# A change to a kernel

A Trainium2 kernel in Tile. Each change is traced through the code before it is run; then its result is given, and at the end why.

## The inputs

From the reference program:

~~~python
D_MODEL = 1024
BATCH = 1
SEQ = 1024
DEPTH = 1
GRID_W = 64
CTX_LEN = 256
GLA_HEADS = 4
GLA_DK = D_MODEL // 2
GLA_DV = D_MODEL
GLA_HK = GLA_DK // GLA_HEADS
GLA_HV = GLA_DV // GLA_HEADS
GLA_RANK = 16
GLA_GATE_NORM = 16.0
GLA_CHUNK = 64
CONV_CH = D_MODEL
CONV_K = 3
N_EXPERTS = 16
EC_CAPACITY = 2
D_EXPERT = 2 * D_MODEL
N_MOD = 6
EPS = 1e-6
P_IN = 2 * GLA_DK + 2 * GLA_DV + 2 * GLA_RANK + 3 * CONV_CH + 2 * D_MODEL
kernel_name = "hybrid_gla_shortconv_ecmoe_dit"
_drawn_inputs = setup_inputs
def setup_inputs(seed: int = 0) -> dict:
    key = jax.random.key(seed)
    ks = jax.random.split(key, 21)
    D = D_MODEL
    def nrm(k, shape, s):
        return jax.random.normal(k, shape, jnp.float32) * s
    return {
        "x": nrm(ks[0], (BATCH, SEQ, D), 1.0),
        "c": nrm(ks[1], (BATCH, D), 1.0),
        "ctx": nrm(ks[2], (BATCH, CTX_LEN, D), 1.0),
        "c_ctx": nrm(ks[3], (D,), 1.0),
        "w_ada": nrm(ks[4], (DEPTH, D, N_MOD * D), 0.5 * D ** -0.5),
        "b_ada": nrm(ks[5], (DEPTH, N_MOD * D), 0.01),
        "norm1_g": 1.0 + nrm(ks[6], (DEPTH, D), 0.05),
        "norm2_g": 1.0 + nrm(ks[7], (DEPTH, D), 0.05),
        "w_in": nrm(ks[8], (DEPTH, D, P_IN), D ** -0.5),
        "gla_w_a_up": nrm(ks[9], (DEPTH, 2, GLA_RANK, GLA_DK), GLA_RANK ** -0.5),
        "gla_b_a": nrm(ks[10], (DEPTH, 2, GLA_DK), 0.1),
        "gla_norm_g": 1.0 + nrm(ks[11], (DEPTH, GLA_HV), 0.05),
        "gla_w_o": nrm(ks[12], (DEPTH, GLA_DV, D), GLA_DV ** -0.5),
        "conv_w": nrm(ks[13], (DEPTH, CONV_K, CONV_CH), CONV_K ** -0.5),
        "conv_w_out": nrm(ks[14], (DEPTH, CONV_CH, D), CONV_CH ** -0.5),
        "merge_w_out": nrm(ks[15], (DEPTH, D, D), D ** -0.5),
        "router_w": nrm(ks[16], (DEPTH, D, N_EXPERTS), D ** -0.5),
        "exp_w_gate": nrm(ks[17], (DEPTH, N_EXPERTS, D, D_EXPERT), D ** -0.5),
        "exp_w_up": nrm(ks[18], (DEPTH, N_EXPERTS, D, D_EXPERT), D ** -0.5),
        "exp_w_down": nrm(ks[19], (DEPTH, N_EXPERTS, D_EXPERT, D), D_EXPERT ** -0.5),
        "final_g": 1.0 + nrm(ks[20], (D,), 0.05),
    }
def setup_inputs(seed=0):
    import zlib
    import numpy as np
    out = dict(_drawn_inputs(seed))
    spreads = {}
    factors = {'ctx': 5.584,
     'c_ctx': 8.0,
     'b_ada': 5.036,
     'norm2_g': 4.853,
     'gla_w_a_up': 2.853,
     'gla_b_a': 8.0,
     'gla_norm_g': 8.0}
    for name, (base, spread) in spreads.items():
        noise = np.random.default_rng([zlib.crc32(name.encode()), seed]).standard_normal(out[name].shape)
        drawn = base * np.exp(spread * noise) if base else spread * noise
        out[name] = __import__('jax').numpy.asarray(drawn.astype(out[name].dtype))
    for name, factor in factors.items():
        out[name] = (out[name] * factor).astype(out[name].dtype)
    return out
~~~

## The kernel

This version passes the check below. Parts that the changes do not touch are left out, as marked.

~~~python
from contextlib import ExitStack
import concourse.bass as bass
import concourse.tile as tile
from concourse import mybir
from concourse.masks import make_identity
from concourse._compat import with_exitstack
F32 = mybir.dt.float32
F32R = mybir.dt.float32r
I32 = mybir.dt.int32
U32 = mybir.dt.uint32
U8 = mybir.dt.uint8
BF16 = mybir.dt.bfloat16
AF = mybir.ActivationFunctionType
OP = mybir.AluOpType
AX = mybir.AxisListType
D = 1024
N = 1024
NCTX = 256
KT = 8
H = 4
DK = 128
DV = 256
C = 128
# ... lines 24 to 28 left out
O_Q, O_K, O_V, O_G, O_LR, O_U, O_BG, O_CG, O_RG, O_RC = 0, 512, 1024, 2048, 3072, 3104, 4128, 5152, 6176, 7200
@with_exitstack
def block_kernel(ctx: ExitStack, tc, x, c, cx, c_ctx, w_ada, b_ada, norm1_g, norm2_g, w_in, w_a_up, b_a,
# ... lines 32 to 34 left out
    V, S, G, T = nc.vector, nc.scalar, nc.gpsimd, nc.tensor
    x, cx, out = x[0], cx[0], out[0]
    w_ada, w_in, w_a_up, gla_w_o = w_ada[0], w_in[0], w_a_up[0], gla_w_o[0]
# ... lines 38 to 44 left out
    dram = ctx.enter_context(tc.tile_pool(name="dram", bufs=1, space=bass.MemoryType.DRAM))
    psum = ctx.enter_context(tc.tile_pool(name="psum", bufs=8, space=bass.MemoryType.PSUM))
    const = ctx.enter_context(tc.tile_pool(name="const", bufs=1))
# ... lines 48 to 58 left out
    def ps(name="ps"):
        return psum.tile([128, 512], F32, name=name, tag="ps")
# ... lines 61 to 63 left out
    def mm3(p, a, b, first, last):
        T.matmul(p, a[0], b[0], start=first, stop=False)
        T.matmul(p, a[0], b[1], start=False, stop=False)
        T.matmul(p, a[1], b[0], start=False, stop=last)
    def products(p, ab, w, first, last, again=False):
        seq = [q for a, b in ab for q in ((a[0], b[0]), (a[0], b[1]) if w == 0 else (a[1], b[0]))]
        seq += [(a[1], b[0]) if w == 0 else (a[0], b[1]) for a, b in ab]
        for i, (a, b) in enumerate(seq):
            T.matmul(p, a, b, start=first and i == 0, stop=last and i == len(seq) - 1, skip_group_check=again)
# ... lines 73 to 76 left out
    def drain(gen, n=None):
        i = 0
        while n is None or i < n:
            try:
                next(gen)
            except StopIteration:
                return True
            i += 1
        return False
    class Stream:
        def __init__(self, units, load, halve, ahead_load, ahead_split):
            self.u, self.load, self.halve = units, load, halve
            self.al, self.asp = ahead_load, ahead_split
            self.limit = len(units)
            self.nl = self.ns = self.nu = 0
            self.raw, self.out = {}, {}
        def fill(self, n=None):
            while self.nl < min(self.limit, self.ns + (n or (self.al(self.ns) if callable(self.al) else self.al))):
                self.raw[self.nl] = self.load(self.u[self.nl])
                self.nl += 1
        def get(self, ahead=None):
            i = self.nu
            self.nu += 1
            want = min(self.limit, i + 1 + (self.asp if ahead is None else ahead))
            while self.ns < want:
                self.fill()
                self.out[self.ns] = self.halve(self.u[self.ns], self.raw.pop(self.ns))
# ... lines 104 to 106 left out
    WRAW, WHL = 3, 3
    def w_load(u):
        src, nk, cols, scale = u
        raw = wts.tile([128, 1024], F32, name="wraw", tag="wraw", bufs=WRAW)
        nc.sync.dma_start(raw.rearrange("p (k c) -> p k c", k=nk), src.rearrange("(k p) c -> p k c", p=128))
        return raw
    def w_halve(u, raw):
        src, nk, cols, scale = u
        if scale == "merge":
            hi, lo = X("mwh"), X("mwl")
            return raw
        hi = wts.tile([128, 1024], F32R, name="whi", tag="whi", bufs=WHL)
        lo = wts.tile([128, 1024], F32R, name="wlo", tag="wlo", bufs=WHL)
        if scale == "dve":
            V.tensor_copy(hi, raw)
            V.tensor_sub(lo, raw, hi.bitcast(F32))
        elif scale is None:
            split(hi, lo, raw)
        else:
            for k in range(nk):
                q = slice(k * cols, (k + 1) * cols)
                S.activation(hi[:, q], raw[:, q], AF.Copy, scale=scale(k))
                V.scalar_tensor_tensor(lo[:, q], raw[:, q], scale(k), hi[:, q].bitcast(F32),
                                       op0=OP.mult, op1=OP.subtract)
        return lambda k: (hi[:, k * cols:(k + 1) * cols], lo[:, k * cols:(k + 1) * cols])
    units = []
    def uz(src, scale=None):
        units.append((src, 8, 128, scale))
    def um(src):
        units.append((src[0:512], 4, 256, None))
        units.append((src[512:1024], 4, 256, None))
    for k in range(KT):
        units.append((w_in[k * 128:(k + 1) * 128, O_V:O_V + 1024], 1, 1024, None))
    for h in range(H):
        uz(w_in[:, O_K + h * DK:O_K + (h + 1) * DK])
    for h in range(H):
# ... lines 143 to 145 left out
        for j in range(4):
            b_ = O_RG if h < 2 else O_RC
            j = 4 * (h % 2) + j
            uz(w_in[:, b_ + j * 128:b_ + (j + 1) * 128])
    for j in range(2):
        uz(w_in[:, O_U + j * 128:O_U + (j + 1) * 128])
    BASE = len(units)
    for j in range(8):
        uz(conv_w_out[:, j * 128:(j + 1) * 128])
    for f in range(2):
        for j in range(8):
            uz(gla_w_o[:, j * 128:(j + 1) * 128], lambda k: vcol("gn", k % 2))
    ws = Stream(units, w_load, w_halve, WRAW, 1)
    ws.limit = BASE
    def get_m():
        a, b = ws.get(2), ws.get(2)
# ... lines 162 to 164 left out
    def rstd_of(dst, ssq, n, cols, eng=None):
# ... lines 166 to 169 left out
        eng.tensor_scalar(a, ssq, 1.0 / n, EPS, op0=OP.mult, op1=OP.add)
# ... lines 171 to 173 left out
        eng.tensor_scalar(t, t, -0.5, 1.5, op0=OP.mult, op1=OP.add)
# ... lines 175 to 177 left out
    ones = const.tile([128, 128], F32, name="ones")
    V.memset(ones, 1.0)
# ... lines 180 to 189 left out
    for nm, ap in (("c", c.rearrange("a (r q) -> (a r) q", q=128)), ("cctx", c_ctx.rearrange("(r q) -> r q", q=128)),
                   ("b_ada", b_ada[:, :2 * D].rearrange("a (r q) -> (a r) q", q=128)),
                   ("g1", norm1_g.rearrange("a (r q) -> (a r) q", q=128)),
                   ("g2", norm2_g.rearrange("a (r q) -> (a r) q", q=128)),
                   ("conv", conv_w.rearrange("a w (r q) -> (a w r) q", q=128)),
# ... lines 195 to 201 left out
    T.transpose(vps[:, :128], vrow, ident)
    vec = const.tile([128, 128], F32, name="vec")
    V.tensor_copy(vec, vps[:, :128])
    def vcol(nm, i=0, n=1):
        return vec[:, VO[nm] + i:VO[nm] + i + n]
    cS = const.tile([128, 2, KT], F32, name="cS")
    sg_ = small.tile([128, 2 * KT], F32, name="sg_")
    S.activation(sg_, vec[:, 0:16], AF.Exp, scale=-1.0)
    V.tensor_scalar(sg_, sg_, 1.0, None, op0=OP.add)
    V.reciprocal(sg_, sg_)
    V.tensor_mul(cS.rearrange("p a b -> p (a b)"), sg_, vec[:, 0:16])
    gp, gpool = open_pool("gp", "right")
    gpool.tile([128, 56], F32, name="pad")
    hp, gw = open_pool("gw", "right")
    hpool = gw
    GB = 15
# ... lines 218 to 224 stand in the diff
        return xt
    def load_rows(src, t0, n):
# ... lines 227 to 233 stand in the diff
            rstd_of(rs, ssq, D, 1)
            V.tensor_scalar(xt, xt, rs, None, op0=OP.mult)
    def transposed(xs, k, p, o):
        for t, xt in enumerate(xs):
            T.transpose(p[:, o + t * 128:o + (t + 1) * 128], xt[:, k * 128:(k + 1) * 128], ident)
    def modulated(p, k, cond, hi, lo):
        w = hi.shape[1]
        y = g2("yt")
        g, b = G1[:, k, cond:cond + 1], mod[:, k, cond:cond + 1]
        if k % 2:
            V.tensor_scalar(y[:, :w], p, g, b, op0=OP.mult, op1=OP.add)
# ... lines 245 to 250 stand in the diff
        j = len(pairs)
        t = X("adaw", F32)
        t3 = t.rearrange("p (k c) -> p k c", k=8)
        for b in range(2):
            nc.sync.dma_start(t3[:, :, b * 128:(b + 1) * 128],
                              w_ada[:, b * D + j * 128:b * D + (j + 1) * 128].rearrange("(k p) c -> p k c", p=128))
        pairs.append(t3)
    load_pair()
    lrraw = hpool.tile([128, KT, 32], F32, name="lrraw")
    nc.sync.dma_start(lrraw, w_in[:, O_LR:O_LR + 32].rearrange("(k p) c -> p k c", p=128))
    ws.fill(1)
    load_pair()
    ws.fill(2)
# ... lines 264 to 268 left out
    smask = gpool.tile([128, N + 1], BF16, name="smask")
    G.memset(smask, 1.0)
    G.memset(smask[:, 0:N + 1:C], 0.0)
# ... lines 272 to 274 left out
    mod = const.tile([128, 16, 2], F32, name="mod")
    G1 = const.tile([128, KT, 2], F32, name="G1")
    cS32 = hpool.tile([128, KT, 32], F32, name="cS32")
    G.memset(cS32, 0.0)
    V.tensor_copy(cS32[:, :, 0:2], cS.rearrange("p a k -> p k a"))
    def ada_mm(j):
        p = ps()
# ... lines 282 to 288 stand in the diff
        p = ps()
        for b in range(2):
            T.transpose(p[:, b * 128:(b + 1) * 128], a[:, b * 128:(b + 1) * 128], ident)
        t = small.tile([128, 2, 2], F32, name="adat", tag="adat")
        V.tensor_reduce(t, p[:, :256].rearrange("p (b q c) -> p b c q", b=2, q=4)[:, :, 0:2, :], axis=AX.X, op=OP.add)
        V.tensor_tensor(mod[:, j:16:8, :], t, vec[:, VO["b_ada"] + j:VO["b_ada"] + 16:8, None].to_broadcast([128, 2, 2]),
                        op=OP.add)
        V.tensor_scalar(G1[:, j, :], mod[:, 8 + j, :], 1.0, vcol("g1", j), op0=OP.add, op1=OP.mult)
    def split_lr():
        for t, eng in ((lrh, 0), (lrl, 1)):
            t4 = t.rearrange("p (k a c) -> p k a c", k=8, a=4)
            if eng == 0:
                for k in range(KT):
                    S.copy(t4[:, k], lrraw[:, k, None, :].to_broadcast([128, 4, 32]))
            else:
                h4 = lrh.rearrange("p (k a c) -> p k a c", k=8, a=4)
                for k in range(KT):
                    V.tensor_tensor(t4[:, k], lrraw[:, k, None, :].to_broadcast([128, 4, 32]), h4[:, k].bitcast(F32),
                                    op=OP.subtract)
    hcX = [(q4("hch", F32R), q4("hcl", F32R)) for g in range(2)]
    hcT = [tuple(a[:, (k % 4) * 256:(k % 4 + 1) * 256] for a in hcX[k // 4]) for k in range(KT)]
    def ctx_in(k):
        p = ps()
        transposed(xc, k, p, 0)
        modulated(p[:, :NCTX], k, 1, *hcT[k])
# ... lines 314 to 328 left out
    for j in range(KT):
        if j + 2 < KT:
# ... lines 331 to 333 left out
        if j in (5, 6):
            xl2.append(load_into(war if j == 5 else wah.bitcast(F32), x, j - 1))
        if j >= 4:
            norm_rows(xl[j - 4:j - 3])
        if j + 1 < KT:
            a = ada_mm(j + 1)
        w = ws.get()
        for t in range(2):
            st = (hcT[j][0][:, t * 128:(t + 1) * 128], hcT[j][1][:, t * 128:(t + 1) * 128])
            for hf in range(2):
                wh, wl = w(0)
                mm3(pv[t][hf], st, (wh[:, hf * 512:(hf + 1) * 512], wl[:, hf * 512:(hf + 1) * 512]), j == 0, j == KT - 1)
            if t == 0 and j + 1 < KT:
                ada_cols(j + 1, a)
        mm3(plr[:, :NCTX], (lrh[:, j * 128:(j + 1) * 128], lrl[:, j * 128:(j + 1) * 128]), hcT[j], j == 0, j == KT - 1)
        if j + 1 < KT:
            ctx_in(j + 1)
    def lr_out(p, w, dst):
        S.copy(dst[0:32], p[0:32, :w])
        S.copy(dst[64:96], p[64:96, :w])
        th = g2("lr_t", F32R)
        S.copy(th[32:64, :w], p[32:64, :w])
        V.tensor_sub(dst[32:64], p[32:64, :w], th[32:64, :w].bitcast(F32))
    def low_rank(src, w, dst):
        p = ps()
        for k in range(KT):
            mm3(p[:, :w], (lrh[:, k * 128:(k + 1) * 128], lrl[:, k * 128:(k + 1) * 128]), src(k), k == 0, k == KT - 1)
        lr_out(p, w, dst)
    def decay_mm(lr, d, h, p):
        T.matmul(p, wa[:, d, h * 128:(h + 1) * 128], lr, start=True, stop=True)
    def decay_in(a, m, p, d, h):
        bcol = vcol("b_a", 4 * d + h)
        S.activation(a, p, AF.Abs, bias=bcol)
        V.tensor_scalar(m, p, bcol, 0.0, op0=OP.add, op1=OP.min)
    def after(e):
        o1 = small.tile([128, 1], F32, name="o1", tag="o1")
        V.tensor_scalar(o1, e[:, 0:1], 0.0, 1.0, op0=OP.mult, op1=OP.add)
        return o1
    def scan(out, m, mk, d):
        if d == 0:
            V.tensor_tensor_scan(out, mk, m, 0.0, op0=OP.mult, op1=OP.add)
        else:
            V.tensor_tensor_scan(out[:, ::-1], mk[:, ::-1], m[:, ::-1], 0.0, op0=OP.mult, op1=OP.add)
    lrc = hpool.tile([96, NCTX], F32R, name="lrc")
    SCX = gpool.tile([128, 2, H, DV], F32, name="SCX")
    one_n = ones[:, 0:1].to_broadcast([128, NCTX])
    ea = xl[2:4]
    ema = SCX.rearrange("p d h e -> p d (h e)")
    def ctx_decay():
# ... lines 383 to 393 left out
        for d in range(2):
            S.activation(ea[d], ea[d], AF.Exp, scale=-1.0)
# ... lines 396 to 404 left out
        for d in range(2):
# ... lines 406 to 408 left out
            for h in range(H):
                q = slice(h * 256, (h + 1) * 256)
                S.activation(ea[d][:, q], ea[d][:, q], AF.Exp, scale=-1.0 / 16, bias=bl[:, h:h + 1])
# ... lines 412 to 421 left out
    for t in range(2):
        xl2.append(load_into(xc[t], x, 6 + t))
    hT = [None] * 8
    hX = [(X(f"hTh{q}"), X(f"hTl{q}")) for q in range(4)]
    def hs(k, a, b):
        o = (k % 2) * 1024
        return hX[k // 2][0][:, o + a:o + b], hX[k // 2][1][:, o + a:o + b]
    def latent_half(xs, f):
# ... lines 430 to 436 stand in the diff
    for h in range(H):
        wk = ws.get()
        if h % 2 == 0:
            pks.append(ps())
        pk = pks[h // 2][:, (h % 2) * 256:(h % 2 + 1) * 256]
        for k in range(KT):
            mm3(pk, wk(k), hcT[k], k == 0, k == KT - 1)
        drain(lh, 2)
        norm_rows(xl2[h:h + 1])
    vcx.append(value_out(1, xl[1]))
    def ctx_states():
        for h in range(H):
            pt = ps()
            for d in range(2):
                for t in range(2):
                    T.transpose(pt[:, (2 * d + t) * 128:(2 * d + t + 1) * 128],
                                ea[d][:, h * 256 + t * 128:h * 256 + (t + 1) * 128], ident)
            kd = g2("kdc")
# ... lines 455 to 457 left out
            for d in range(2):
                for t in range(2):
                    T.matmul(pu[:, d * 256:(d + 1) * 256], kd[:, (2 * d + t) * 128:(2 * d + t + 1) * 128], vcx[t][:, h * DV:(h + 1) * DV],
# ... lines 461 to 463 left out
    lrx = gpool.tile([96, N], F32R, name="lrx")
# ... lines 465 to 467 left out
    low_rank(lambda k: hs(k, 0, 512), 512, lrx[:, 0:512])
    drain(cd, 1)
    drain(lh, 2)
    def tokens(p, w, t2):
        for b in range(2):
            t = 2 * t2 + b
            for g in range(2):
                mmw(p[:, b * 256:(b + 1) * 256], [(hs(k, t * 128, (t + 1) * 128), w(k)) for k in range(4 * g, 4 * g + 4)],
                    1, g == 0, g == 1)
    def value_block(wv, vt, t2):
        p = ps()
        tokens(p, wv, t2)
        S.copy(vt[t2 // 2][:, (t2 % 2) * 512:(t2 % 2 + 1) * 512], p)
# ... lines 481 to 487 left out
    low_rank(lambda k: hs(k, 512, 1024), 512, lrx[:, 512:1024])
    drain(cd)
    og_d = dram.tile([8, 128, N], F32, name="og_d")
    sig_d = dram.tile([2, 8, 128, N], F32, name="sig_d")
    MID, LAST = (C // 2 - 1, C // 2), (C - 1, 0)
    def head_decay(h, E, RC, S0):
        am, pp = [], []
        for d in range(2):
# ... lines 496 to 500 left out
            am.append((a, m))
        for d in range(2):
            S.activation(am[d][0], am[d][0], AF.Exp, scale=-1.0)
        o1 = after(am[1][0])
        yield
        for d in range(2):
# ... lines 507 to 509 left out
            scan(a, m, smask[:, d:N + d], d)
            b3 = a.rearrange("p (c s) -> p c s", s=C)
            mid, last = b3[:, :, MID[d]], b3[:, :, LAST[d]]
# ... lines 513 to 521 left out
            V.tensor_tensor(m3, b3, mid[:, :, None].to_broadcast([128, NCH, C]), op=OP.subtract)
            RC.append(r)
            yield
        for d in range(2):
            a, m = am[d]
            r = RC[d]
            S.activation(r, r, AF.Exp, scale=1.0 / 16)
            S.activation(a, m, AF.Exp, scale=1.0 / 16)
            S.activation(m, m, AF.Exp, scale=-1.0 / 16)
            E.append((a, m))
        yield
    def head_start(h, RC, S0):
        for d in range(2):
            r = RC[d]
            s0 = gw.tile([128, DV], F32, name="s0", tag="sf" if d == 0 else "s0b", bufs=4 if d == 0 else 1)
            V.tensor_scalar(s0, SCX[:, d, h, :], r[:, NCH:], None, op0=OP.mult)
            S0.append(s0)
    def head_core(h, E, RC, S0, vtile, o, ssq):
        qin, kin = [E[0][0], E[1][0]], [E[0][1], E[1][1]]
        def decay_keys(d):
            kd = g4("kd")
            c0 = 0 if d == 0 else 1
            kd3, ki3 = kd.rearrange("p (c s) -> p c s", s=C), kin[d].rearrange("p (c s) -> p c s", s=C)
            V.tensor_tensor(kd3[:, c0:c0 + NCH - 1], ki3[:, c0:c0 + NCH - 1],
                            RC[d][:, c0:c0 + NCH - 1, None].to_broadcast([128, NCH - 1, C]), op=OP.mult)
            return kd
        def to_tokens(kd, kt, lo_, hi_):
            p = ps()
            for c_ in range(lo_, hi_):
                T.transpose(p[:, (c_ % 4) * 128:(c_ % 4 + 1) * 128], kd[:, c_ * 128:(c_ + 1) * 128], ident)
            S.copy(kt[:, lo_ * 128:hi_ * 128], p[:, (lo_ % 4) * 128:(lo_ % 4 + hi_ - lo_) * 128])
        def outer(kt, c_, p):
            T.matmul(p, kt[:, c_ * 128:(c_ + 1) * 128], vtile(c_), start=True, stop=True)
        def update(d, c_, p, s_in, s_out):
            V.scalar_tensor_tensor(s_out, s_in, RC[d][:, c_:c_ + 1], p, op0=OP.mult, op1=OP.add)
# ... lines 557 to 564 left out
        SB = [sb_[c_ // 4][:, (c_ % 4) * 256:(c_ % 4 + 1) * 256] for c_ in range(NCH - 1)] + [S0[1]]
        for g in ((7, 6), (5, 4), (3, 2), (1,)):
            p = ps()
            for i, c_ in enumerate(g):
                outer(ktb, c_, p[:, i * 256:(i + 1) * 256])
            for i, c_ in enumerate(g):
                update(1, c_, p[:, i * 256:(i + 1) * 256], SB[c_], SB[c_ - 1])
# ... lines 572 to 578 left out
        def scores(j2):
            pa = ps()
            for d in range(2):
                for j in range(2):
                    c_ = 2 * j2 + j
                    T.matmul(pa[:, (2 * d + j) * 128:(2 * d + j + 1) * 128], kin[d][:, c_ * 128:(c_ + 1) * 128],
                             qin[d][:, c_ * 128:(c_ + 1) * 128], start=True, stop=True)
            for d in range(2):
                V.copy_predicated(AFZ[d], maskf if d == 0 else maskb, pa[:, d * 256:(d + 1) * 256])
            A = gw.tile([128, 256], F32, name="A", tag="A", bufs=2)
            V.tensor_add(A, AFZ[0], AFZ[1])
            return A
        def forward(j2):
            p = ps()
            cs = [c_ for c_ in (2 * j2, 2 * j2 + 1) if c_ < NCH - 1]
            for i, c_ in enumerate(cs):
                outer(ktf, c_, p[:, i * 256:(i + 1) * 256])
            for i, c_ in enumerate(cs):
                sn = gw.tile([128, DV], F32, name="sf", tag="sf", bufs=4)
                update(0, c_, p[:, i * 256:(i + 1) * 256], SF[c_], sn)
                SF.append(sn)
        A = scores(0)
        yield
        forward(0)
        for j2 in range(4):
# ... lines 604 to 606 left out
            for j in range(2):
                c_ = 2 * j2 + j
                pp = p[:, j * 256:(j + 1) * 256]
                T.matmul(pp, A[:, j * 128:(j + 1) * 128], vtile(c_), start=True, stop=False)
                T.matmul(pp, qin[0][:, c_ * 128:(c_ + 1) * 128], SF[c_], start=False, stop=False)
                T.matmul(pp, qin[1][:, c_ * 128:(c_ + 1) * 128], SB[c_], start=False, stop=True)
            oo = o[j2 // 2][:, (j2 % 2) * 512:(j2 % 2 + 1) * 512]
            S.copy(oo, p)
            for j in range(2):
                sq = gw.tile([128, DV], BF16, name="sqo", tag="sqo", bufs=1)
                S.activation(sq, oo[:, j * 256:(j + 1) * 256], AF.Square, accum_out=ssq[:, 2 * j2 + j:2 * j2 + j + 1])
            if j2 < 3:
                forward(j2 + 1)
            A = An
        yield
    def gate_block(which, j, f, w):
        p = ps()
        for i, _ in enumerate(products(p, [(w(k), hs(k, f * 512, (f + 1) * 512)) for k in range(KT)], 0, True, True)):
            if i == 11:
                yield
        sgm = g2("sgm")
        S.activation(sgm, p, AF.Sigmoid)
        nc.gpsimd.dma_start(sig_d[which, j, :, f * 512:(f + 1) * 512], sgm)
        yield
    def gates(h):
        for j in range(4):
            w = ws.get()
            for f in range(2):
                yield from gate_block(0 if h < 2 else 1, 4 * (h % 2) + j, f, w)
    def og_store(h, o, f):
        for j in range(2):
            p = ps()
            for t in range(4):
                T.transpose(p[:, t * 128:(t + 1) * 128], o[f][:, t * 256 + j * 128:t * 256 + (j + 1) * 128], ident)
# ... lines 641 to 646 stand in the diff
        hd = head_decay(h, E, RC, S0)
        if h:
            drain(hd, 1)
            wv = get_m()
            vt = [g4("v0"), None]
        for t2 in range(0 if h else 2, 4):
            if t2 == 2:
                vt[1] = g4("v1")
            value_block(wv, vt, t2)
# ... lines 656 to 661 stand in the diff
            wqk = ws.get()
            for f in range(2):
                p = ps()
                for i, _ in enumerate(products(p, [(wqk(k), hs(k, f * 512, (f + 1) * 512)) for k in range(KT)], 0, True, True)):
                    if h == 0 and b == 1 and i % 6 == 5:
                        drain(cs_, 1)
                for d in range(2):
                    e = E[d][b][:, f * 512:(f + 1) * 512]
# ... lines 670 to 673 left out
        if h == 0:
            drain(cs_)
        head_start(h, RC, S0)
        o = [g4("o0"), g4("o1")]
        ssq = small.tile([128, NCH], F32, name="ssq_o", tag="ssq_o")
        core = head_core(h, E, RC, S0, vtile, o, ssq)
        gt = gates(h)
# ... lines 681 to 686 stand in the diff
        def scale_store(f, h=h, o=o, rs=rs):
            for t in range(4 * f, 4 * f + 4):
                os_ = o[f][:, (t % 4) * 256:(t % 4 + 1) * 256]
# ... lines 690 to 695 stand in the diff
        for f in range(2):
            pu0[i, f] = p = ps()
            mmw(p, [(w(k), hs(k, f * 512, (f + 1) * 512)) for k in range(KT)])
        if late:
            late.pop()()
    close(hp)
    close(gp)
    yp, ypool = open_pool("yp", "right")
    cp, cpool = open_pool("cp", "right")
# ... lines 705 to 762 stand in the diff
    def whole(*raw):
        hi = wts.tile([128, 1024], F32R, name="whi", tag="whi", bufs=WHL)
        lo = wts.tile([128, 1024], F32R, name="wlo", tag="wlo", bufs=WHL)
        w_ = 1024 // len(raw)
        for i, r in enumerate(raw):
            split(hi[:, i * w_:(i + 1) * w_], lo[:, i * w_:(i + 1) * w_], r)
        return part(hi, lo), part(hi, lo, 512)
    raws = {}
    def pair_load(n):
        if n < len(PAIRS) and n not in raws:
            b_, jp = PAIRS[n]
            raws[n] = [w_load((w_in[:, b_ + j * 128:b_ + (j + 1) * 128], 8, 128, None)) for j in (2 * jp, 2 * jp + 1)]
    def weights_side(n, A):
        if n >= len(PAIRS):
            return
        a, b = raws[n]
        A[1, 1], A[1, 2] = whole(a)
        yield
        s_ = cpool.tile([128, 1024], F32, name="s12", tag="s12", bufs=1)
        V.tensor_tensor(s_[:, :512], b[:, :512], b[:, 512:], op=OP.add)
        V.tensor_sub(s_[:, 512:], s_[:, :512], a[:, :512])
        A["s1"], A["s2"] = whole(s_)
        yield
# ... lines 786 to 796 stand in the diff
            hi, lo = TT[n]
# ... lines 798 to 847 stand in the diff
                s_ = t2_("u")
                S.copy(s_, p)
            else:
                V.tensor_tensor(s_, p, s_, op=OP.add)
            us[i, f] = s_
        return finish
    def times(p, s_, o):
        if s_ is not None:
            V.tensor_tensor(s_, p, s_, op=OP.add)
            p = s_
        V.tensor_tensor(o, p, o, op=OP.mult)
    def fin_cg(jp):
        def finish(i, f, p, s_):
# ... lines 861 to 867 stand in the diff
            us[i, f] = cvt
        return finish
    def fin_bg(jp):
        def finish(i, f, p, s_):
            times(p, s_, us[i, f])
            nc.gpsimd.dma_start(cv_d[2 * jp + i, :, f * 512:(f + 1) * 512], us[i, f])
        return finish
    def fin_g(jp):
        ot = {}
        for i, f in ((0, 0), (1, 1), (0, 1), (1, 0)):
            ot[i, f] = t2_("ot")
            nc.gpsimd.dma_start(ot[i, f], og_d[2 * jp + i, :, f * 512:(f + 1) * 512])
        def finish(i, f, p, s_):
# ... lines 881 to 889 stand in the diff
    cvT = [[None, None], [None, None]]
    def cv_load():
        for f in range(2):
            for g in range(2):
                hi, lo = cvT[g][f] = (Y("cvh"), Y("cvl"))
                for k in range(4):
                    t = t2_("cvt")
                    nc.gpsimd.dma_start(t, cv_d[4 * g + k, :, f * 512:(f + 1) * 512])
                    split(hi[:, k * 512:(k + 1) * 512], lo[:, k * 512:(k + 1) * 512], t)
                    yield
    def cv(k, f):
# ... lines 901 to 916 stand in the diff
    ogX = [[None, None], [None, None]]
    def og_load():
        for f in range(2):
            for g in range(2):
                hi, lo = X("ogh"), X("ogl")
                ogX[g][f] = (hi, lo)
                for k in range(4):
                    t = t2_("ogl")
# ... lines 925 to 930 left out
    for j in range(8):
        w = ws.get()
        for f in range(2):
            sgm = t2_("sgl")
            nc.gpsimd.dma_start(sgm, sig_d[1, j, :, f * 512:(f + 1) * 512])
            p = ps()
            mmw(p, [(w(k), cv(k, f)) for k in range(KT)])
            V.tensor_tensor(sgm, p, sgm, op=OP.mult)
# ... lines 939 to 945 stand in the diff
        f, o_ = t // 4, (k % 4) * 512 + (t % 4) * 128
        return mgX[k // 4][f][0][:, o_:o_ + 128], mgX[k // 4][f][1][:, o_:o_ + 128]
    MW = {}
    def merge_weights(nb):
        for kk in range(2):
            hi, lo = X("mwh"), X("mwl")
            MW[nb, kk] = (hi, lo)
            for q in range(2):
                raw = wts.tile([128, 2, 512], F32, name="wraw", tag="wraw", bufs=WRAW)
                r_ = kk * 512 + q * 256
                nc.sync.dma_start(raw, merge_w_out[r_:r_ + 256, nb * 512:(nb + 1) * 512].rearrange("(k p) c -> p k c", p=128))
                V.tensor_tensor(raw, raw, gt1[:, None, nb * 512:(nb + 1) * 512].to_broadcast([128, 2, 512]), op=OP.mult)
                split(hi[:, q * 1024:(q + 1) * 1024], lo[:, q * 1024:(q + 1) * 1024], raw.rearrange("p a b -> p (a b)"))
                yield
    for f in range(2):
        if f == 1:
            nc.gpsimd.dma_start(gt1, mod_d[0:1, :].to_broadcast([128, D]))
            mw0 = merge_weights(0)
        for j in range(8):
            w = ws.get()
            sgm, pt = t2_("sgl"), t2_("pt")
# ... lines 967 to 969 left out
            mmw(p, [(w(k), og(k, f)) for k in range(KT)])
# ... lines 971 to 984 left out
    DOWN = ((0, 0), (0, 1), (0, 2), (1, 0), (1, 1), (1, 2), (0, 3), (1, 3))
    for e in range(NE):
        for nb in range(4):
            for src in (w_gate, w_up):
                for kk in range(2):
                    eunits.append(src[e, kk * 512:(kk + 1) * 512, nb * 512:(nb + 1) * 512])
        for n2, kk in DOWN:
            eunits.append(w_down[e, kk * 512:(kk + 1) * 512, n2 * 512:(n2 + 1) * 512])
# ... lines 993 to 1005 left out
    def e_load(src, raw=None, gate=None):
        if raw is None:
            raw = ring()
        if gate is not None:
            gate[0].tensor_copy(raw[:, 0:1], gate[1])
        nc.sync.dma_start(raw.rearrange("p (k c) -> p k c", k=4), src.rearrange("(k p) c -> p k c", p=128))
        return raw
    def e_halve(u, raw):
        hi, lo = (xpool.tile([128, 2048], F32R, name=n, tag="X", bufs=6) for n in ("ewh", "ewl"))
        if es.ns < 3:
            S.activation(hi, raw, AF.Copy, scale=one_t)
            first.append((hi, lo, raw))
        elif es.ns < 5 or es.ns >= len(eunits) - 2:
            for q in range(4):
                q = slice(q * 512, (q + 1) * 512)
                split(hi[:, q], lo[:, q], raw[:, q])
        else:
            split(hi, lo, raw)
        return lambda k: (hi[:, k * 512:(k + 1) * 512], lo[:, k * 512:(k + 1) * 512])
    es = Stream(eunits, e_load, e_halve, lambda ns: RING + sum(ns <= i for i in SIDE), 2)
    es.limit = len(eunits) - 8
# ... lines 1027 to 1030 left out
    def e_first(*idx, gate=None):
        for i in idx:
            es.raw[i] = e_load(eunits[i], side() if i in SIDE else None, gate)
# ... lines 1034 to 1056 left out
    x1_d = dram.tile([N, D], F32, name="x1_d")
    h2_d = dram.tile([N, D], F32, name="h2_d")
    mrow = mpool.tile([32, 128], F32, name="mrow", tag="x1T", bufs=1)
    nc.gpsimd.dma_start(mrow[0:24], mod_d[1:4, :].rearrange("a (r q) -> (a r) q", q=128))
    nc.gpsimd.dma_start(mrow[24:32], final_g.rearrange("(r q) -> r q", q=128))
    wr = mpool.tile([128, KT, NE], F32, name="wr")
    nc.gpsimd.dma_start(wr, router_w.rearrange("(k p) e -> p k e", p=128))
    xh = [None] * 8
    def x_load(*ts):
        a = ts[0] * 128
        if len(ts) == 2:
            t2 = side().rearrange("p (a c) -> p a c", a=2)
            nc.sync.dma_start(t2, x[a:a + 256, :].rearrange("(a p) c -> p a c", p=128))
            xh[ts[0]], xh[ts[1]] = t2[:, 0], t2[:, 1]
        else:
            xh[ts[0]] = mpool.tile([128, D], F32, name="x1", tag="x1", bufs=1)
            nc.sync.dma_start(xh[ts[0]], x[a:a + 128, :])
    x_load(0, 1)
    x_load(2, 3)
    wr2 = mpool.tile([128, KT, 32], F32, name="wr2")
# ... lines 1077 to 1084 left out
    g2c = rp.tile([128, KT], F32, name="g2c")
    def router_weights():
        p = ps()
        T.transpose(p[:, :32], mrow, ident[:32, :32])
        V.tensor_copy(mc, p[:, :32])
        V.scalar_tensor_tensor(g2c, mc[:, 8:16], 1.0, vcol("g2", 0, 8), op0=OP.add, op1=OP.mult)
        V.tensor_tensor(wr2[:, :, :NE], wr, g2c[:, :, None].to_broadcast([128, KT, NE]), op=OP.mult)
        shb = mpool.tile([128, KT, 128], F32, name="shb", tag="h2", bufs=2)
        V.tensor_copy(shb, mc[:, 0:8, None].to_broadcast([128, KT, 128]))
# ... lines 1094 to 1096 left out
        for k in range(KT):
            T.matmul(p[:, :NE], shb[:, k], wr[:, k], start=(k == 0), stop=(k == KT - 1))
# ... lines 1099 to 1101 left out
    def finish_tile(t, xt):
        nc.gpsimd.dma_start(x1_d[t * 128:(t + 1) * 128, :], xt)
        sq = mpool.tile([128, D], BF16, name="sq2", tag="sq2", bufs=1)
        ssq = small.tile([128, 1], F32, name="ssq2", tag="ssq2")
        S.activation(sq, xt, AF.Square, accum_out=ssq)
        rs = small.tile([128, 1], F32, name="rs2", tag="rs2", bufs=4)
        rstd_of(rs, ssq, D, 1, G)
        yield
        yield
        xT = mpool.tile([128, D], F32, name="x1T", tag="x1T", bufs=1)
        for g in range(2):
            pt = ps()
            for k in range(4):
                kk = 4 * g + k
# ... lines 1116 to 1119 left out
        S.activation(h2, xt, AF.Copy, scale=rs)
# ... lines 1121 to 1133 left out
        V.scalar_tensor_tensor(lg, lg, rs, br, op0=OP.mult, op1=OP.add)
        mx = small.tile([128, 1], F32, name="mx", tag="mx")
        V.tensor_reduce(mx, lg, axis=AX.X, op=OP.max, negate=True)
        sm = small.tile([128, 1], F32, name="sm", tag="sm")
        S.activation(lg, lg, AF.Exp, bias=mx, accum_out=sm)
# ... lines 1139 to 1142 left out
        V.tensor_scalar(af, lg, sm, None, op0=OP.mult)
# ... lines 1144 to 1199 left out
    def step(n=3):
        for g in pend[:]:
            if drain(g, 1):
                pend.remove(g)
        for _ in range(n):
            drain(sg_, 1)
            drain(sa_, 1)
# ... lines 1207 to 1215 left out
        V.tensor_tensor(xx, p, xx, op=OP.add)
# ... lines 1217 to 1243 left out
    V.tensor_reduce(tcol, tmin, axis=AX.X, op=OP.min)
# ... lines 1245 to 1253 left out
    V.tensor_tensor_scan(cum.rearrange(flat), seg, sel.rearrange(flat), 0.0, op0=OP.mult, op1=OP.add)
# ... lines 1255 to 1315 left out
    V.tensor_scalar(one_g, tok[0][3], 0.0, 1.0, op0=OP.mult, op1=OP.add)
    def first_low(i):
        hi, lo, raw = first[i]
        for q in range(4):
            s_ = slice(q * 512, (q + 1) * 512)
# ... lines 1321 to 1344 left out
    def put(gen, *places):
        for where, b in places:
            where[b].append(lambda: drain(gen, 1))
    def hidden(e, nb, st):
        sg = ep.tile([128, 512], F32, name="sge", tag="sge", bufs=2)
# ... lines 1350 to 1359 left out
        hi, lo = (st["hd"][:, i, nb % 2] for i in range(2))
# ... lines 1361 to 1386 left out
        es.limit = len(eunits)
# ... lines 1388 to 1390 left out
    def row_sum(t):
        sq = ep.tile([128, D], BF16, name="sq3", tag="oh", bufs=1)
        S.activation(sq, xs[t], AF.Square, accum_out=ssq[:, t:t + 1])
# ... lines 1394 to 1398 left out
    def last_rows(n2, st):
# ... lines 1400 to 1402 left out
        sq = ep.tile([128, 512], F32, name="sq4", tag="sge", bufs=2)
# ... lines 1404 to 1413 left out
    with tc.manual_schedule(engines={mybir.EngineType.PE, mybir.EngineType.Activation, mybir.EngineType.DVE}):
        for g in range(NE * NB):
            e, b = divmod(g, NB)
            if b == 0:
# ... lines 1418 to 1421 left out
                if e + 1 < NE:
                    put(gather(e + 1), (post, g + 4), (pre, g + 6), (post, g + 7))
                    pre[g + 17].append(lambda e=e: lt.update(ei=expert_in(e + 1)))
                    for w_, b_ in ((pre, 17), (post, 17), (pre, 20), (post, 20)):
                        w_[g + b_].append(lambda: drain(lt["ei"], 1))
# ... lines 1427 to 1438 left out
            else:
                n2, kk = DOWN[b - 16]
# ... lines 1441 to 1463 left out
def kernel(**inputs):
# ... lines 1465 to 1469 left out
    for name in _INS:
        a = _np.ascontiguousarray(inputs[name])
        arrays[f"in_{name}_dram"] = a
        args.append(nc.dram_tensor(f"in_{name}_dram", a.shape, mybir.dt.from_np(a.dtype), kind="ExternalInput").ap())
# ... lines 1474 to 1478 left out
~~~

## The check

Each version is built for the chip and then run in the instruction-level simulator with its race detector on. The run must end, and the outputs must be finite and agree with the reference within bounds. A version can fail by a data race, a semaphore race, a deadlock, NaN or inf, wrong values, a read of memory that it has not written, or a refusal by the build. The simulator fills memory that was never written with NaN and refuses most reads of bytes that still belong to an earlier tile. Tile gives a tile its slot at its first write; tiles of one tag take their slots in the order in which the code first writes them, while other ready work may be reordered; a deadlock over slots is found when the kernel is built.

## Change 1, to the kernel above

~~~diff
--- before.py
+++ after.py
@@ -218,7 +218,7 @@
     def g4(name, dt=F32):
         return gw.tile([128, N], dt, name=name, tag="g4", bufs=GB)
     def g2(name, dt=F32):
-        return gw.tile([128, 512], dt, name=name, tag="g2", bufs=4)
+        return gw.tile([128, 512], dt, name=name, tag="g2", bufs=5)
     q4 = g4
     def load_into(xt, src, t):
         nc.sync.dma_start(xt, src[t * 128:(t + 1) * 128, :])
@@ -227,7 +227,7 @@
         return [load_into(q4("xt"), src, t0 + t) for t in range(n)]
     def norm_rows(xs):
         for xt in xs:
-            sq = gw.tile([128, D], BF16, name="sq", tag="g2", bufs=4)
+            sq = gw.tile([128, D], BF16, name="sq", tag="g2", bufs=5)
             ssq = small.tile([128, 1], F32, name="ssq_h", tag="ssq_h")
             S.activation(sq, xt, AF.Square, accum_out=ssq)
             rs = small.tile([128, 1], F32, name="rs_h", tag="rs_h")
@@ -245,6 +245,8 @@
         else:
             S.activation(y[:, :w], p, AF.Identity, bias=b, scale=g)
         split(hi, lo, y[:, :w])
+        return y
+    y_d = dram.tile([8, 128, N], F32, name="y_d")
     xc = load_rows(cx, 0, 2)
     pairs = []
     def load_pair():
@@ -282,7 +284,7 @@
         for k in range(KT):
             q = 32 * (k % 4)
             T.matmul(p[q:q + 32, :256], cS32[:, k], pairs[j][:, k], start=(k < 4), stop=(k >= 4))
-        a = hpool.tile([128, 256], F32, name="ada", tag="ada", bufs=2)
+        a = hpool.tile([128, 256], F32, name="ada", tag="A", bufs=2)
         V.tensor_copy(a, p[:, :256])
         return a
     def ada_cols(j, a):
@@ -430,7 +432,8 @@
         for k in range(KT):
             p = ps()
             transposed(xs, k, p, 0)
-            modulated(p, k, 0, *hs(k, f * 512, (f + 1) * 512))
+            y = modulated(p, k, 0, *hs(k, f * 512, (f + 1) * 512))
+            nc.gpsimd.dma_start(y_d[k, :, f * 512:(f + 1) * 512], y)
             yield
     lh = latent_half(xl, 0)
     pks = []
@@ -641,6 +644,28 @@
             st = g2("ogs")
             S.copy(st, p)
             nc.gpsimd.dma_start(og_d[2 * h + j, :, f * 512:(f + 1) * 512], st)
+    mod_d = dram.tile([4, D], F32, name="mod_d")
+    def later_modulation():
+        n = 0
+        for i in range(8):
+            acc = g2("acc")
+            c0 = 2 * D + i * 512
+            for k in range(KT):
+                raw = g2("raw2")
+                nc.sync.dma_start(raw, w_ada[k * 128:(k + 1) * 128, c0:c0 + 512])
+                yield
+                if k == 0:
+                    V.tensor_scalar(acc, raw, cS[:, 0, 0:1], None, op0=OP.mult)
+                else:
+                    V.scalar_tensor_tensor(acc, raw, cS[:, 0, k:k + 1], acc, op0=OP.mult, op1=OP.add)
+            brow = g2("brow")[0:1]
+            nc.sync.dma_start(brow, b_ada[:, c0:c0 + 512])
+            yield
+            p = ps()
+            T.matmul(p[0:1, :], ones[:, 0:1], acc, start=True, stop=True)
+            V.tensor_tensor(brow, p[0:1, :], brow, op=OP.add)
+            nc.gpsimd.dma_start(mod_d[i // 2:i // 2 + 1, (i % 2) * 512:(i % 2 + 1) * 512], brow)
+    lm = later_modulation()
     late = []
     for h in range(H):
         E, RC, S0 = [], [], []
@@ -656,6 +681,8 @@
             drain(hd, 1)
             if t2 == 0 and late:
                 late.pop()()
+            if h:
+                drain(lm, 1)
         drain(hd)
         vtile = lambda t: vt[t // 4][:, (t % 4) * 256:(t % 4 + 1) * 256]
         for b in range(2):
@@ -681,6 +708,7 @@
         drain(core, 1)
         while not drain(gt, 1):
             drain(core, 1)
+            drain(lm, 1)
         drain(core)
         rs = small.tile([128, NCH], F32, name="rs_o", tag="rs_o")
         rstd_of(rs, ssq, DV, NCH)
@@ -690,6 +718,7 @@
                 V.tensor_scalar(os_, os_, rs[:, t:t + 1], None, op0=OP.mult)
             og_store(h, o, f)
         late.append(lambda f_=scale_store: (f_(0), f_(1)))
+    drain(lm)
     pu0 = {}
     for i in range(2):
         w = ws.get()
@@ -705,58 +734,35 @@
     def Y(name):
         return ypool.tile([128, 2048], F32R, name=name, tag="Y", bufs=8)
     def t2_(name):
-        return cpool.tile([128, 512], F32, name=name, tag="t2", bufs=11)
-    mod_d = dram.tile([4, D], F32, name="mod_d")
-    onr = cpool.tile([128, 2], F32R, name="onr")
-    V.tensor_copy(onr, ones[:, 0:2])
-    def later_modulation():
-        for i in range(8):
-            acc = t2_("acc")
-            c0 = 2 * D + i * 512
-            for kk in range(4):
-                raw = cpool.tile([128, 2, 512], F32, name="raw2", tag="raw2", bufs=1)
-                nc.gpsimd.dma_start(raw, w_ada[kk * 256:(kk + 1) * 256, c0:c0 + 512].rearrange("(k p) c -> p k c", p=128))
-                for k2 in range(2):
-                    k = 2 * kk + k2
-                    if k == 0:
-                        V.tensor_scalar(acc, raw[:, 0], cS[:, 0, 0:1], None, op0=OP.mult)
-                    else:
-                        V.scalar_tensor_tensor(acc, raw[:, k2], cS[:, 0, k:k + 1], acc, op0=OP.mult, op1=OP.add)
-                yield
-            brow = cpool.tile([1, 512], F32, name="brow", tag="brow", bufs=1)
-            nc.gpsimd.dma_start(brow, b_ada[:, c0:c0 + 512])
-            ph = cpool.tile([128, 2, 512], F32, name="raw2", tag="raw2", bufs=1)
-            p = ps()
-            T.matmul(p[0:1, :], ones[:, 0:1], acc, start=True, stop=True)
-            V.tensor_tensor(brow, p[0:1, :], brow, op=OP.add)
-            nc.gpsimd.dma_start(mod_d[i // 2:i // 2 + 1, (i % 2) * 512:(i % 2 + 1) * 512], brow)
-            yield
-    lm = later_modulation()
+        return cpool.tile([128, 512], F32, name=name, tag="t2", bufs=14)
     cv_d = dram.tile([8, 128, N], F32, name="cv_d")
     og2_d = dram.tile([8, 128, N], F32, name="og2_d")
     TT = {n: (Y(f"t{n}h"), Y(f"t{n}l")) for n in (1, 2, 3)}
     def tokens_split():
+        y = {}
         for k in range(4):
-            y = {}
-            def cut(n, t):
+            for r, c_ in ((0, 1), (0, 0), (1, 1), (1, 0)):
+                y[k, r, c_] = t = t2_("yq")
+                nc.sync.dma_start(t, y_d[4 * r + k, :, c_ * 512:(c_ + 1) * 512])
+            def cut(n, t, k=k):
                 if n == 4:
                     hi, lo = hs(k, 512, 1024)
                 else:
                     hi, lo = (a[:, k * 512:(k + 1) * 512] for a in TT[n])
                 split(hi, lo, t)
-            for r, c_ in ((0, 1), (0, 0), (1, 1), (1, 0)):
-                t = y[r, c_] = t2_("yq")
-                hi, lo = hs(4 * r + k, c_ * 512, (c_ + 1) * 512)
-                V.tensor_tensor(t, hi.bitcast(F32), lo.bitcast(F32), op=OP.add)
-            t1 = t2 = y[0, 0]
-            V.tensor_sub(t1, y[0, 1], y[0, 0])
+            t1, t2, t3, t4 = y[k, 0, 0], y[k, 1, 1], y[k, 0, 1], y[k, 1, 0]
+            V.tensor_sub(t1, t3, t1)
+            V.tensor_sub(t3, t2, t3)
+            V.tensor_sub(t2, t2, t1)
             cut(1, t1)
-            V.tensor_sub(y[0, 1], y[1, 1], y[0, 1])
-            V.tensor_sub(t2, y[1, 1], t1)
             cut(2, t2)
-            cut(3, y[0, 1])
-            V.tensor_sub(y[1, 0], y[1, 0], t2)
-            cut(4, y[1, 0])
+            V.tensor_sub(t4, t4, t2)
+            yield
+            y[k] = (cut, t3, t4)
+        for k in range(4):
+            c_, t3, t4 = y[k]
+            c_(3, t3)
+            c_(4, t4)
             yield
     def part(hi, lo, o=0):
         return lambda k: (hi[:, o + k * 128:o + (k + 1) * 128], lo[:, o + k * 128:o + (k + 1) * 128])
@@ -786,11 +792,11 @@
         V.tensor_sub(b[:, :512], a[:, :512], b[:, :512])
         V.tensor_sub(a[:, 512:], a[:, 512:], s_[:, 512:])
         A["s3"], A["s4"] = whole(b[:, :512], a[:, 512:])
+        pair_load(n + 1)
         yield
         w3 = cpool.tile([128, 2, 512], F32R, name="w3", tag="w3", bufs=1)
         split(w3[:, 0], w3[:, 1], b[:, 512:])
         A[2, 2] = part(w3[:, 0], w3[:, 1])
-        pair_load(n + 1)
         yield
     def tk(n):
         if n in TT:
@@ -798,50 +804,83 @@
             return lambda k: (hi[:, k * 512:(k + 1) * 512], lo[:, k * 512:(k + 1) * 512])
         r, c_ = n
         return lambda k: hs(4 * r + k, c_ * 512, (c_ + 1) * 512)
-    def pair(n, finish, beside):
+    def pair(n, finish, t_first=False):
         A, A_next = ops[n], ops.setdefault(n + 1, {})
         nxt_ = weights_side(n + 1, A_next)
         def prod(p, a, b, first=True):
             mmw(p, [(A[a](k), tk(b)(k)) for k in range(4)], 0, first, True, not first)
-            beside()
-        def snap(p):
-            t = t2_("snap")
+            for f in behind[:]:
+                f()
+            behind.clear()
+        def snap(p, name="snap"):
+            t = t2_(name)
             S.copy(t, p)
             return t
+        def later(f):
+            behind.append(f)
+        def step():
+            later(lambda: drain(nxt_, 1))
+        t = {}
+        def keep(n_, p):
+            later(lambda: t.update({n_: snap(p)}))
         b1, b2, b3 = ps(), ps(), ps()
-        prod(b1, (1, 1), (0, 0))
-        p1 = snap(b1)
-        prod(b2, (1, 2), (1, 0))
-        finish(0, 0, b2, p1)
-        drain(nxt_, 1)
-        prod(b1, "s2", 2, False)
-        u2 = snap(b1)
+        if not t_first:
+            prod(b1, (1, 1), (0, 0))
+            keep("p1", b1)
+            prod(b2, (1, 2), (1, 0))
+            step()
+            later(lambda: finish(0, 0, b2, t["p1"]))
+            prod(b1, "s2", 2, False)
+            keep("u2", b1)
+            prod(b3, "s1", 1)
+            keep("p5", b3)
+            step()
+            prod(b1, "s3", 3, False)
+            keep("u3", b1)
+            prod(b3, "s4", (1, 1), False)
+            step()
+            later(lambda: finish(1, 1, t["u3"], t["p5"]))
+            later(lambda: finish(0, 1, b3, t["u2"]))
+            prod(b1, (2, 2), (0, 1), False)
+            step()
+            later(lambda: finish(1, 0, b1, None))
+            return
+        prod(b1, "s2", 2)
+        keep("p6", b1)
         prod(b3, "s1", 1)
-        p5 = snap(b3)
-        drain(nxt_, 1)
+        keep("p5", b3)
         prod(b1, "s3", 3, False)
-        finish(1, 1, b1, p5)
+        prod(b2, (1, 1), (0, 0))
+        keep("p1", b2)
         prod(b3, "s4", (1, 1), False)
-        finish(0, 1, b3, u2)
-        drain(nxt_, 1)
+        def sums():
+            V.tensor_tensor(t["p5"], t["p5"], t["p1"], op=OP.add)
+            V.tensor_tensor(t["p6"], t["p6"], t["p1"], op=OP.add)
+            V.tensor_tensor(t["p5"], b1, t["p5"], op=OP.add)
+        later(sums)
+        later(lambda: finish(1, 1, t["p5"], None))
+        prod(b2, (1, 2), (1, 0), False)
+        later(lambda: finish(0, 1, b3, t["p6"]))
+        later(lambda: finish(0, 0, b2, None))
         prod(b1, (2, 2), (0, 1), False)
-        finish(1, 0, b1, None)
-        drain(nxt_, 1)
+        later(lambda: finish(1, 0, b1, t["p1"]))
+    behind = []
     PAIRS = [(b_, jp) for jp in range(4) for b_ in (O_U, O_CG, O_BG)][1:] + [(O_G, jp) for jp in range(4)]
     ops = {0: {}}
     pair_load(0)
     us = {}
+    order = tc.manual_schedule(engines={mybir.EngineType.PE, mybir.EngineType.Activation, mybir.EngineType.DVE})
+    order.__enter__()
+    ts = tokens_split()
+    w0 = weights_side(0, ops[0])
+    drain(ts, 4)
+    drain(w0, 1)
     for (i, f), p in pu0.items():
         us[i, f] = t2_("u")
         S.copy(us[i, f], p)
-    ts = tokens_split()
-    w0 = weights_side(0, ops[0])
-    drain(w0, 1)
-    drain(ts, 3)
-    drain(w0, 1)
-    drain(ts, 1)
-    drain(w0)
-    drain(ts)
+        drain(ts, 1)
+        if i or f:
+            drain(w0, 1)
     def fin_u(jp):
         def finish(i, f, p, s_):
             if s_ is None:
@@ -861,7 +900,7 @@
             j, u = 2 * jp + i, us[i, f]
             times(p, s_, u)
             cvt = t2_("cv")
-            V.tensor_scalar(cvt, u, vcol("conv", 8 + j), None, op0=OP.mult)
+            S.activation(cvt, u, AF.Copy, scale=vcol("conv", 8 + j))
             u3, c3 = u.rearrange("p (r w) -> p r w", w=64), cvt.rearrange("p (r w) -> p r w", w=64)
             V.scalar_tensor_tensor(c3[:, :, 1:], u3[:, :, :63], vcol("conv", j), c3[:, :, 1:], op0=OP.mult, op1=OP.add)
             V.scalar_tensor_tensor(c3[:, :, :63], u3[:, :, 1:], vcol("conv", 16 + j), c3[:, :, :63], op0=OP.mult, op1=OP.add)
@@ -881,9 +920,8 @@
             if s_ is not None:
                 V.tensor_tensor(s_, p, s_, op=OP.add)
                 p = s_
-            sg = t2_("sgg")
-            S.activation(sg, p, AF.Sigmoid)
-            V.tensor_tensor(sg, p, sg, op=OP.mult)
+            sg = s_ if s_ is not None else t2_("sgg")
+            S.activation(sg, p, AF.Silu)
             V.tensor_tensor(sg, sg, ot[i, f], op=OP.mult)
             nc.gpsimd.dma_start(og2_d[2 * jp + i, :, f * 512:(f + 1) * 512], sg)
         return finish
@@ -901,16 +939,14 @@
         return cvT[k // 4][f][0][:, (k % 4) * 512:(k % 4 + 1) * 512], cvT[k // 4][f][1][:, (k % 4) * 512:(k % 4 + 1) * 512]
     cl = cv_load()
     for n, (b_, jp) in enumerate(PAIRS):
-        left = [4]
-        def beside(n=n, left=left):
-            if n == len(PAIRS) - 1 and left[0]:
-                drain(cl, 1)
-                left[0] -= 1
-            elif n < len(PAIRS) - 1:
-                drain(lm, 1)
-        pair(n, {O_U: fin_u, O_CG: fin_cg, O_BG: fin_bg, O_G: fin_g}[b_](jp), beside)
-    drain(lm)
-    ws.limit = len(units)
+        last_ = n == len(PAIRS) - 1
+        if last_:
+            drain(cl, 4)
+            ws.limit = len(units)
+        pair(n, {O_U: fin_u, O_CG: fin_cg, O_BG: fin_bg, O_G: fin_g}[b_](jp), last_)
+    for f in behind:
+        f()
+    order.__exit__(None, None, None)
     ws.fill()
     drain(cl)
     P_d = dram.tile([8, 128, N], F32, name="P_d")
@@ -939,7 +975,7 @@
             nc.gpsimd.dma_start(P_d[j, :, f * 512:(f + 1) * 512], sgm)
             drain(ol, 1)
     drain(ol)
-    gt1 = cpool.tile([128, D], F32, name="gt1", tag="raw2", bufs=1)
+    gt1 = cpool.tile([128, D], F32, name="gt1", tag="s12", bufs=1)
     mgF = [[(Y("mgh"), Y("mgl")) for g in range(2)] for f in range(2)]
     mgX = [[mgF[f][g] for f in range(2)] for g in range(2)]
     def mg(k, t):
~~~

### Trace

1. Hunks in order.
   - Tag `g2` goes from 4 to 5 slots (2 KiB each).
   - `modulated` returns `y`; new DRAM tile `y_d`.
   - `ada` moves to tag `A`.
   - `latent_half` stores `y` to `y_d`.
   - `later_modulation` moves up into the head loop, on `g2` tiles; it is drained there and finished before `pu0`.
   - Tag `t2` goes from 11 to 14; `raw2`, `brow`, `onr` leave `cpool`.
   - `tokens_split` reads `y_d` in two phases.
   - `pair_load` comes one segment earlier.
   - `pair` defers PSUM readers through `behind` and gains a `t_first` form, used for the last pair.
   - A manual schedule of PE, ACT and DVE wraps the pairs.
   - The conv centre tap moves to ACT; the gate uses `AF.Silu`; `gt1` takes tag `s12`.

2. Space. `gw` gains 2048 bytes for `g2` and loses `ada`, 2 × 256 × 4 = 2048. Tag `A` already holds two [128,256] F32 tiles, so `ada` adds nothing there. `cpool` gains 3 × 2048 = 6144 and loses `raw2` 2 × 512 × 4 = 4096, `brow` 2048 and `onr`. Neither pool grows. `gt1` is [128,1024] F32, the same as `s12`.

3. Does `y_d` hold what is read? `modulated(p, k, 0, ...)` has w = 512, so `y[:, :w]` is the whole tile, and the store covers `y_d[k, :, f*512:...]`. The context call fills only 256 columns, but its return value is dropped. Both halves f run before `pu0`, since `low_rank` and `pu0` need those `hs` columns. The load of `y_d[4*r+k, :, c_*512...]` matches the former `hs(4*r+k, ...)`. It is a pool tile in DRAM, so Tile orders store before load.

4. Can `g2` lock up with `later_modulation`? Across yields the generator pins `acc` and one `raw`, or `acc` and `brow`: two of 5. The rest (`sgm`, `ogs`, `kdc`) are written, read or stored, and freed by instructions already emitted whenever `lm` is drained. `acc` is first written after its first `raw`, and its last reader is the `ones` matmul in the same i. Three slots remain, so no first write waits on a later release.

5. Values of that generator: for k = 0 `w_ada[0:128, c0:c0+512]` by `cS[:, 0, 0:1]`, for k = 7 rows 896 to 1023 by `cS[:, 0, 7:8]`; the same sum as before. `brow` is a [1,512] slice, loaded from `b_ada[:, c0:...]` before the add. `drain(lm)` precedes `close(hp)`, so no tile outlives the pool, and `mod_d` is complete before `gt1` and `mrow` read it.

6. `tokens_split`, k = 0. t1 = y01 − y00; t3 = y11 − y01; t2 = y11 − t1; t4 = y10 − t2. The removed lines gave the same four, and each operand still holds its old value when read: t3 is overwritten after t1 used it, t2 after t3 used it. Cuts 1 and 2 follow at once; t3 and t4 wait for phase two. `k=k` binds the right column.

7. Slots of `t2` there. Each k takes 4 and frees 2: 4, 6, 8, then 10 at k = 3, with 8 left. The `pu0` loop adds one `u` and frees two per trip: at most 9 live. Fourteen suffice. Phase two runs four times in that loop, so `TT[3]` and `hs(k, 512, 1024)` are complete. Cut 4 overwrites `hs` only after the `pu0` matmuls, which were emitted earlier and are tracked readers.

8. `w0` has four segments; `drain(w0, 1)` runs once and then for three of the four `pu0` items. All are done before the first pair, and `pair_load(1)` came in the third.

9. Does an early `pair_load` starve `wraw` (3 slots)? Raw a and b hold two; the new a takes the third, and the new b needs a's slot. a is last read by `whole(b[:, :512], a[:, 512:])`, emitted before the load. b's second half is read in segment 4 and keeps its own slot. `ws` holds none, as `limit` stayed at `BASE` and `ws.fill()` comes after the region.

10. Deferred readers in a normal pair. `prod(b2)` emits its matmuls and then `snap(b1)`; only afterwards does `prod(b1, "s2", 2, False)` accumulate. `u2` is snapped behind the `s1` product, before `s3`. `p5` is snapped behind `s3`, before `s4` adds to b3. `u3` is snapped behind `s4`, before `(2, 2)` adds to b1. Every partial sum is read before it grows, and the semaphore on the bank makes PE wait. The sums remain P1+P2, U3+P5, U2+P5+P3 and U3+P4.

11. Weight slots, `whi`/`wlo` at 3. The next pair's segment 1 is emitted behind product 3, when the (1,1)/(1,2) tile was last used by product 2. Segment 2 comes behind product 5, after s2 and s1 were used. Segment 3 is behind product 7, after s3 and s4. Segment 4 runs behind the next pair's first product; `w3` was last used by product 7, and `A[2, 2]` is needed only at that pair's last product. With PE, ACT and DVE in emission order, every release stands before the write that needs it.

12. PSUM: at a pair change the old b1 waits for its finish while the new b1 starts, and the pair needs three. Two pairs need at most 6 of 8; `pu0`'s four plus three is 7. `t2` in pairs: for CG four `u`, four snaps and one `cvt`; for G one old `ot`, four new, four snaps and an `sgg`. Each stays under 14.

13. The last pair. b1 = P6, snapped; b3 = P5, snapped; b1 += P7; b2 = P1; b3 += P3; P1 is snapped before b2 takes P2. `sums` makes p5 = P5+P1+P6+P7 and p6 = P6+P1, reading b1 before product 7. The outputs are p5, b3+p6, b2 and b1+p1 with b1 = P6+P7+P4: the same four blocks. The trailing loop runs the last finish.

14. `drain(cl, 4)` before it fills one `cvh`/`cvl`: `TT` holds 6 of 8 `Y`, so two are free. `cv_d` was stored in BG pairs whose last finish is emitted in the first G pair.

15. `S.activation(sg, p, AF.Silu)` replaces sigmoid times p; with `s_` it works in place, elementwise. Silu is among the functions the Trainium skill lists for ScalarE. A Copy with a [128,1] scale is legal and already appears for `h2`.

16. No printed line gives a fault. The riskiest access is the accumulate into b1 and b3 after a deferred snap; `behind` is emptied after each product, before the next, which closes it. Some risk remains in the body of `split`, which is left out, and in the second manual region. The forecast is a pass.

Verdict before the run: it passes the check (chance of passing: 80 in 100).

### Result

The version passed the check. It also gave the right result on a Trainium2 chip.

## Why change 1 passed

A near version produced NaN or inf:

~~~text
NonfiniteError: mod_d_1277 has 512 nan elements, 16.666666666666664%
~~~

From that version to this one:

~~~diff
--- before.py
+++ after.py
@@ -682,4 +682,6 @@
             if t2 == 0 and late:
                 late.pop()()
+            if h:
+                drain(lm, 1)
         drain(hd)
         vtile = lambda t: vt[t // 4][:, (t % 4) * 256:(t % 4 + 1) * 256]
@@ -717,4 +719,5 @@
             og_store(h, o, f)
         late.append(lambda f_=scale_store: (f_(0), f_(1)))
+    drain(lm)
     pu0 = {}
     for i in range(2):
@@ -790,9 +793,9 @@
         V.tensor_sub(a[:, 512:], a[:, 512:], s_[:, 512:])
         A["s3"], A["s4"] = whole(b[:, :512], a[:, 512:])
+        pair_load(n + 1)
         yield
         w3 = cpool.tile([128, 2, 512], F32R, name="w3", tag="w3", bufs=1)
         split(w3[:, 0], w3[:, 1], b[:, 512:])
         A[2, 2] = part(w3[:, 0], w3[:, 1])
-        pair_load(n + 1)
         yield
     def tk(n):
@@ -850,5 +853,5 @@
         prod(b2, (1, 1), (0, 0))
         keep("p1", b2)
-        prod(b2, (1, 2), (1, 0), False)
+        prod(b3, "s4", (1, 1), False)
         def sums():
             V.tensor_tensor(t["p5"], t["p5"], t["p1"], op=OP.add)
@@ -856,8 +859,8 @@
             V.tensor_tensor(t["p5"], b1, t["p5"], op=OP.add)
         later(sums)
+        later(lambda: finish(1, 1, t["p5"], None))
+        prod(b2, (1, 2), (1, 0), False)
+        later(lambda: finish(0, 1, b3, t["p6"]))
         later(lambda: finish(0, 0, b2, None))
-        prod(b3, "s4", (1, 1), False)
-        later(lambda: finish(1, 1, t["p5"], None))
-        later(lambda: finish(0, 1, b3, t["p6"]))
         prod(b1, (2, 2), (0, 1), False)
         later(lambda: finish(1, 0, b1, t["p1"]))
~~~

The near version broke in `later_modulation`, which emits instructions only when something drains it. It yields 9 times per i (8 after `raw` loads, 1 after `brow`), so the `mod_d` store of i comes on call 9(i+1)+1: call 64 for i = 6, call 73 for i = 7.

The near version has only the drain in `while not drain(gt, 1)`. A gate block yields at `i == 11` and at its end, taking `products` to yield per product (its yield line is not printed). That gives 4 × 2 × 2 = 16 calls a head, 64 over four heads. The stores for i = 0 to 6 are emitted; the one for i = 7, `mod_d[3:4, 512:1024]`, is not.

The message fits: 512 NaN elements, and 512 of 3072 is 16.67 percent. 3072 is the size of `mod_d[1:4, :]`, so the read into `mrow` is the likely one.

The passing version adds 4 calls for each of h = 1, 2, 3, giving 76, above the 73 needed. `drain(lm)` before `pu0` then guarantees the end whatever the count. The deciding rule comes from the code (an unresumed generator emits nothing) and from the stated check that unwritten memory holds NaN.

The trace in hindsight. The forecast was right. Step 5 decided it: it names `drain(lm)` as ahead of `close(hp)` and `mod_d` as complete before `gt1` and `mrow` read it. It did not count the calls (73 needed, 76 given in the loops), but the unconditional drain makes that count unnecessary.

Two reasons are not right as written. Step 16 says that emptying `behind` after each product closes the risk. A snap queued after one product runs only behind the matmuls of the next product, so it is safe only where that next product goes to another bank, as steps 10 and 13 check. The near version broke this as well: `keep("p1", b2)` was followed at once by `prod(b2, (1, 2), (1, 0), False)`, so `p1` would have held P1+P2; the message does not report that fault. Step 9 says that `limit` stayed at `BASE`; it is raised inside the region before the last pair, but nothing fills `ws` until the `ws.fill()` after the region.

Step 16 left the body of `split` and the second manual region open; the pass settles both for this version, in the simulator and in the reported chip run. Step 4's slot argument rests partly on left-out lines of `ctx_states`, and step 3 on the left-out call that runs the second `latent_half`.

To carry over. When work is moved into a generator that other loops advance a step at a time, count its yields against the calls those loops make, and check that an unconditional drain stands before the first reader of what it writes.
